# A change to a kernel

A Trainium2 kernel in raw Bass. Each change is traced through the code before it is run; then its result is given, and at the end why.

## The inputs

From the reference program:

~~~python
D_MODEL = 1024
BATCH = 1
SEQ = 256
DEPTH = 2
MOBA_HEADS = 8
HEAD_DIM = 64
MOBA_BLOCK = 256
MOBA_TOPK = 3
MOBA_Q_CHUNK = 16
MLA_HEADS = 8
MLA_Q_LORA = 384
MLA_KV_LORA = 256
MLA_NOPE = 64
MLA_ROPE = 32
MLA_V = 64
ROPE_THETA = 10000.0
DIFF_HEADS = 4
DIFF_QK = 64
DIFF_V = 2 * DIFF_QK
PLE_DIM = 256
Q_BLOCK = 128
NORM_EPS = 1e-5
NEG = -1e30
MOBA_W = MOBA_HEADS * HEAD_DIM
MLA_W = MLA_HEADS * MLA_V
DIFF_W = DIFF_HEADS * DIFF_V
DIFF_QK_W = DIFF_HEADS * 2 * DIFF_QK
IN_SIZES = (MOBA_W, MOBA_W, MOBA_W, MOBA_W,
            MLA_Q_LORA, MLA_KV_LORA, MLA_ROPE, MLA_W,
            DIFF_QK_W, DIFF_QK_W, DIFF_W, DIFF_W)
IN_WIDTH = sum(IN_SIZES)
N_BRANCH = 3
ALPHA = (2 * DEPTH) ** 0.25
BETA = (8 * DEPTH) ** -0.25
D_MIX = D_MODEL
GROUP_DIM = 64
W_A = D_MIX // 4
W_SSD = D_MIX // 2
W_CONF = D_MIX - W_A - W_SSD
A_CONV = 3
SSD_HEAD_DIM = 64
SSD_HEADS = W_SSD // SSD_HEAD_DIM
SSD_GROUPS = 2
SSD_STATE = 128
SSD_CONV = 4
SSD_CHUNK = 128
CONF_KERNEL = 31
def setup_inputs(seed=0):
    out = dict(first_inputs(seed))
    for name, value in second_inputs(seed + 1).items():
        if name != "x":
            out[name + "_2"] = value
    return out
def setup_inputs(seed=0):
    import zlib
    import numpy as np
    out = dict(_drawn_inputs(seed))
    spreads = {}
    factors = {'mla_q_norm_g': 8.0,
     'mla_kv_norm_g': 8.0,
     'diff_lambda': 2.862,
     'diff_subln_g': 8.0,
     'b_merge': 8.0,
     'conf_ln_g_2': 4.339,
     'conf_ln_b_2': 5.741,
     'norm_final_2': 8.107,
     'conv_ssd_b_2': 3.349,
     'ssd_norm_w_2': 3.432,
     'norm_ffn_2': 2.703}
    for name, (base, spread) in spreads.items():
        noise = np.random.default_rng([zlib.crc32(name.encode()), seed]).standard_normal(out[name].shape)
        drawn = base * np.exp(spread * noise) if base else spread * noise
        out[name] = __import__('jax').numpy.asarray(drawn.astype(out[name].dtype))
    for name, factor in factors.items():
        out[name] = (out[name] * factor).astype(out[name].dtype)
    return out
~~~

## The kernel

This version passes the check below. Parts that the changes do not touch are left out, as marked.

~~~python
from contextlib import ExitStack
import numpy as np
import concourse.bass as bass
from concourse import mybir
F32 = mybir.dt.float32
ACT = mybir.ActivationFunctionType
ALU = mybir.AluOpType
AX = mybir.AxisListType
P = 128
S = 256
TT = S // P
D = 1024
DT = D // P
LAYERS = 2
HEADS = 8
HD = 64
# ... lines 17 to 22 left out
EXPERTS = 8
TOP = 2
FFE = 3584
# ... lines 26 to 28 left out
SPLITS_E = 3
UNITS_E = 42
SLOT = 2048
# ... lines 32 to 41 left out
C_IDENT, C_DIST, C_MASK, C_TRI, C_MASKT, C_ROT, C_COS, C_SIN, C_LAM, C_DESC, C_IOTA, C_END = (
# ... lines 43 to 64 left out
    half = ROPE // 2
# ... lines 66 to 84 left out
    def at(self, turn, n):
        return turn * self.per + n
# ... lines 87 to 90 left out
        self.bank = [(own or {}).get(n, i % banks) for i, n in enumerate(self.names)]
# ... lines 92 to 108 left out
        before = [i for i in range(g) if self.bank[i] == self.bank[g]]
# ... lines 110 to 171 left out
def build_kernel(nc, a, out):
    ctx = ExitStack()
    with ctx:
# ... lines 175 to 180 left out
        def signal(name, per=0):
            return Signal(sem(name), per)
        bank = [ctx.enter_context(nc.psum_tensor(f"bank{i}", [P, 512], F32)) for i in range(8)]
# ... lines 184 to 190 left out
        xT = sb("xT", [P, DT, S])
# ... lines 192 to 194 left out
        sq = sb("sq", [P, DT, S])
# ... lines 196 to 198 left out
        ident = cst[:, C_IDENT:C_IDENT + P]
# ... lines 200 to 254 left out
        yeh = sb_r("result_e_high", [P, D], m0)
# ... lines 256 to 263 left out
        yel = (yel0, yel1)
# ... lines 265 to 273 left out
        over_n = m2.enter_context(nc.sbuf_tensor("over_n", [P, 4], mybir.dt.int32))
# ... lines 275 to 302 left out
        put = sb_r("put", [P, S], m2)
        hd = sb("hd", [P, 512], m2)
        hdTh = sb_r("hidden_turned_high", [P, 4, P], m2)
        hdTl = sb_r("hidden_turned_low", [P, 4, P], m2)
# ... lines 307 to 310 left out
        xgh, xgl = (xgh0, xgh1), (xgl0, xgl1)
        wlast = rs2[:, :, :].rearrange("p a s -> p (a s)")
        lsum = over[:, 3, :]
        ewh = sb_r("expert_weights_high", [P, SPLITS_E, SLOT], m2)
        ewl = sb_r("expert_weights_low", [P, SPLITS_E, SLOT], m2)
# ... lines 316 to 319 left out
        eh_done, el_done, e_used = (signal(n, UNITS_E) for n in (
# ... lines 321 to 373 left out
        def views(b, n=2):
            return bank[b][:, :].rearrange("p (t s) -> p t s", t=n)
# ... lines 376 to 402 left out
        HS = FFE // 512
# ... lines 404 to 411 left out
                return w_free.h, RING + kinds[:v + 1].count("plain")
            return lo_done.h, 2 * kinds[:v + 1].count("split")
        OVER = TOP * S // (P + 1)
        def source(name, layer, c0, cols, k):
# ... lines 416 to 423 stand in the diff
        G2 = Groups(ORDER2, full2, {"a": d2a, "v": d2v}, BANKS2)
        rt_full = signal("router_full")
        over_ready = signal("over_list_ready")
        def unit_used(eng, turn, m, s=0):
            eng.wait_ge(e_used.h, turn * UNITS_E + s * 6 + (m + 1))
        @block.sync
        def _(sp):
            sp.dma_start(cst[:, 0:P], a["cst"][:, 0:P]).then_inc(ident_in, 16)
            sp.dma_start(y[:, 0:DT, :].rearrange("p (t a) s -> p t (a s)", t=TT),
                         a["x"][0].rearrange("(t p) d -> p t d", p=P)).then_inc(x_in, 16)
            for layer in range(LAYERS):
                for u, (name, c0, cols, k) in enumerate(UNITS1[layer]):
                    sp.wait_ge(*slot_freed(layer * N_UNITS1 + u))
# ... lines 437 to 439 left out
                    sp.dma_start(unit_view(u % RING, cols, k), dram.rearrange("(k p) n -> p k n", p=P)).then_inc(
                        landed[u % RING].h, 16)
                    if layer == 0 and u == RING - 1:
                        sp.dma_start(cst[:, P:], a["cst"][:, P:]).then_inc(cst_in, 16)
            for u, unit in enumerate(units2):
                sp.wait_ge(*slot_freed(first_units + u))
                sp.dma_start(unit_view(u % RING, unit[3], unit[4]), source(*unit)).then_inc(
                    landed[u % RING].h, 16)
                if unit[0] == "w_out_2" and unit[2] == 512:
                    sp.wait_ge(full2.h, full2.at(unit[1], G2.index("z1") + 1))
                    sp.dma_start(wo3, source("w_out_2", unit[1], 768, 256, 8)).then_inc(wo3_in.h, 16)
            sp.dma_start(wr_flat, source("moe_router_2", 0, 0, 8, 8)).then_inc(router_in, 16)
            def load(turn, e, m, name, half, step, s=0):
# ... lines 453 to 459 left out
                if not (isinstance(turn, int) and turn * UNITS_E + m < RING_E):
                    sp.wait_ge(el_done.h, turn * UNITS_E + s * 6 + (m - RING_E + 1))
                sp.dma_start(view, dram.rearrange("o (k p) n -> p (o k) n", p=P)).then_inc(
                    landed_e[slot_e(m)].h, 16)
            def expert(turn, e, ahead=None, done=0):
                with sp.Fori(0, HS - 1 - done) as s:
                    for j, (name, half) in enumerate(STEP_E):
                        load(turn, e, 4 + 6 * done + j, name, half, s + (done if name == "moe_w_down_2" else done + 1), s)
                for j, (name, half) in enumerate(STEP_E):
                    if ahead is not None:
                        down = name == "moe_w_down_2"
                        load(turn, e if down else ahead, UNITS_E - 2 + j, name, half, HS - 1 if down else 0)
                if ahead is None:
                    for n in range(2):
                        load(turn, e, UNITS_E - 2 + n, "moe_w_down_2", 1 - n, HS - 1)
            FIRST_E = (("moe_w_gate_2", 0), ("moe_w_gate_2", 1), ("moe_w_up_2", 0), ("moe_w_up_2", 1))
            sp.wait_ge(full2.h, full2.at(1, G2.index("ab") + 1))
            for m in range(3):
                load(0, 0, m, *FIRST_E[m], 0)
            sp.wait_ge(full2.h, full2.at(1, G2.index("wo0") + 1))
            load(0, 0, 3, *FIRST_E[3], 0)
            sp.wait_ge(full2.h, full2.at(1, G2.index("wo1") + 1))
            load(0, 0, 4, "moe_w_gate_2", 0, 1)
            sp.wait_ge(full2.h, full2.at(1, G2.index("wo2") + 1))
# ... lines 484 to 486 left out
            expert(0, 0, 1, done=1)
            with sp.Fori(1, EXPERTS - 1) as e:
                expert(e, e, e + 1)
            expert(EXPERTS - 1, EXPERTS - 1)
            sp.wait_ge(over_ready.h, 1)
            n_over = sp.value_load(over_n[0:1, 0:1], min_val=0, max_val=OVER)
            with sp.Fori(0, OVER) as k:
                with sp.If(n_over > k):
                    e = sp.value_load(over_n[0:1, bass.ds(k + 1, 1)], min_val=0, max_val=EXPERTS - 1)
                    for m in range(4):
# ... lines 497 to 503 stand in the diff
        par2_in = signal("mixer_params_landed", 16)
        sq_ready, std_ready = signal("norm_squares", 4), signal("norm_std", 1)
        halved, diag_ready = signal("params_halved", 1), signal("conf_diagonals_ready", 1)
# ... lines 507 to 520 left out
        mo_t, mo_g, mo_h, hT_full, hT_high, hT_ready = (signal(n, HS) for n in (
# ... lines 522 to 525 left out
        put_full, put_ready = signal("gates_turned", 1), signal("gatesT_ready", 1)
        ye_high, ye_done = signal("result_e_high", 2), signal("result_e_out", 2)
        comb_full = signal("combine_full", 4)
        comb = signal("combined", 4)
# ... lines 530 to 533 left out
        last_sum, last_log, last_std, last_in = (
# ... lines 535 to 537 left out
        fin_full = signal("result_full")
        @block.tensor
        def _(pe):
            owed = [None]
            def mm(dst, w, x, start, stop, share=False):
                ins = pe.matmul(dst, w, x, start=start, stop=stop, skip_group_check=share)
                if owed[0]:
                    ins.then_inc(owed[0].h, 1)
                    owed[0] = None
                return ins
            def split_project(b, slot, lo_at, x, count):
                wh, wl = (w[:, slot, :].rearrange("p (k n) -> p k n", n=S) for w in (whi, wlo))
                for t in range(2):
                    pe.wait_ge(lo_done.h, lo_at + t)
                    cols = slice(t * P, (t + 1) * P)
# ... lines 553 to 557 left out
            def split_project_first(b, slot, lo_at, x, count, wait_high, wait_low):
                wh, wl = (w[:, slot, :].rearrange("p (k n) -> p k n", n=S) for w in (whi, wlo))
                pe.wait_ge(lo_done.h, lo_at + 1)
                for kk in range(DT):
                    if kk % 2 == 0:
                        wait_high(kk // 2)
                    for t in range(2):
                        cols = slice(t * P, (t + 1) * P)
# ... lines 566 to 575 left out
            def split_half(b, half, slot, lo_at, x, count):
                wh, wl = (w[:, slot, :].rearrange("p (k n) -> p k n", n=512) for w in (whi, wlo))
                pe.wait_ge(lo_done.h, lo_at + half)
                for t in range(2):
                    cols = slice(half * S + t * P, half * S + (t + 1) * P)
# ... lines 581 to 588 left out
            def split_values(b, slot, lo_at, x, count):
                wh, wl = (w[:, slot, :].rearrange("p (k n) -> p k n", n=S) for w in (whi, wlo))
# ... lines 591 to 612 left out
            def layer_body(layer):
# ... lines 614 to 646 left out
                def scores(n):
# ... lines 648 to 660 left out
                    def qk(m):
# ... lines 662 to 664 left out
                        part = slice(HD * (m % 2), HD * (m % 2) + HD)
# ... lines 666 to 983 left out
            def down(slot, lo_at, h_at, x):
                wh, wl = (w[:, slot, :].rearrange("p (k n) -> p k n", n=D) for w in (whi, wlo))
                for half in range(2):
# ... lines 987 to 989 left out
                    for t in range(half, DT, 2):
                        cols = slice(t * P, (t + 1) * P)
                        for kk in range(2):
                            mm(views(4 + t // 2)[:, half, :], wh[:, kk, cols], hfh[:, x, kk, :], False, False, share=True)
                            mm(views(4 + t // 2)[:, half, :], wh[:, kk, cols], hfl[:, x, kk, :], False, False, share=True)
                            ins = mm(views(4 + t // 2)[:, half, :], wl[:, kk, cols], hfh[:, x, kk, :], False, False,
                                     share=True)
# ... lines 997 to 1048 left out
            def gather(pair, part, buf, banks=(6, 7)):
                if part == 0:
                    pe.wait_ge(picked.h, picked.at(pair, 2))
                for n, b in enumerate(banks):
                    for kk in range(2):
                        k = 4 * part + 2 * n + kk
                        for t in range(TT):
                            cols = slice(k * P, (k + 1) * P)
# ... lines 1057 to 1060 left out
            def turn_places(turn, pair, buf, half):
                pe.wait_ge(picked.h, picked.at(pair, half + 1))
                pe.wait_ge(gates_in.h, gates_in.at(pair, half + 1))
                slots = slice(half * P, half * P + P)
                for t in range(TT):
                    pe.transpose(bank[5][:, t * P:(t + 1) * P], pick[:, buf, t, slots].bitcast(F32), ident)
                for t in range(TT):
                    ins = mm(bank[5][:, S:S + 2], pick[:, buf, t, slots].bitcast(F32), gsel[:, buf, t, :], t == 0,
                             t == TT - 1)
                ins.then_inc(put_full.h, 1)
            def combine(turn, js, banks):
                for j, b in zip(js, banks):
                    for t in range(2):
                        part = 2 * j + t
# ... lines 1075 to 1078 left out
            def x_of(side):
                buf, half = side
                slots = slice(half * P, half * P + P)
                return xgh[buf][:, :, slots], xgl[buf][:, :, slots]
            def project_e(turn, m, half, b, side, s=0):
                wh, wl = (w[:, m % SPLITS_E, :].rearrange("p (k n) -> p k n", n=512) for w in (ewh, ewl))
                pe.wait_ge(eh_done.h, turn * UNITS_E + s * 6 + (m + 1))
                xh_e, xl_e = x_of(side)
                for kk in range(4):
                    k = 4 * half + kk
                    mm(bank[b][:, :], xh_e[:, k, :], wh[:, kk, :], k == 0, False)
                    mm(bank[b][:, :], xl_e[:, k, :], wh[:, kk, :], False, False)
                pe.wait_ge(el_done.h, turn * UNITS_E + s * 6 + (m + 1))
                for kk in range(4):
                    k = 4 * half + kk
                    ins = mm(bank[b][:, :], xh_e[:, k, :], wl[:, kk, :], False, k == DT - 1)
                ins.then_inc(e_used.h, 1)
            def down_e(turn, m, half, s=0, first=False):
                wh, wl = (w[:, m % SPLITS_E, :].rearrange("p (k n) -> p k n", n=D) for w in (ewh, ewl))
                pe.wait_ge(eh_done.h, turn * UNITS_E + s * 6 + (m + 1))
                for kk in range(2):
                    for n in range(2):
                        cols = slice(n * 512, n * 512 + 512)
                        mm(bank[3 + n][:, :], hdTh[:, 2 * half + kk, :], wh[:, kk, cols], first and kk == 0, False,
                           share=True)
                        mm(bank[3 + n][:, :], hdTl[:, 2 * half + kk, :], wh[:, kk, cols], False, False, share=True)
                pe.wait_ge(el_done.h, turn * UNITS_E + s * 6 + (m + 1))
                for kk in range(2):
                    for n in range(2):
# ... lines 1108 to 1113 stand in the diff
                    ins = pe.transpose(bank[2][:, c * P:(c + 1) * P], hd[:, c * P:(c + 1) * P], ident)
                ins.then_inc(hT_full.h, 1)
            def first_step(turn, pair, side):
                gather(pair, 0, side[0])
                gather(pair, 1, side[0], (4, 5))
                pe.wait_ge(xgl_ready.h, xgl_ready.at(pair, 4))
                for m in range(4):
                    project_e(turn, m, m % 2, m // 2, side)
            def middle_step(turn, side, s):
                pe.wait_ge(mo_g.h, turn * HS + s + 2)
# ... lines 1124 to 1127 left out
                pe.wait_ge(hT_ready.h, turn * HS + s + 2)
# ... lines 1129 to 1131 left out
            def expert(turn, pair, side, before=None, following=None, ahead=None):
                pe.wait_ge(mo_g.h, turn * HS + 1)
# ... lines 1134 to 1136 left out
                if before is not None:
                    pe.wait_ge(ye_done.h, ye_done.at(turn, 0))
                    pe.wait_ge(put_ready.h, put_ready.at(turn, 0))
                    combine(before, (0, 1, 2), (5, 6, 7))
                project_e(turn, 6, 0, 1, side)
                pe.wait_ge(hT_ready.h, turn * HS + 1)
                down_e(turn, 7, 1, first=True)
                project_e(turn, 8, 1, 1, side)
                if before is not None:
                    pe.wait_ge(comb.h, comb.at(before, 1))
                    combine(before, (3,), (5,))
                down_e(turn, 9, 0)
                if ahead is not None:
                    if before is not None:
                        pe.wait_ge(comb.h, comb.at(before, 3))
                    gather(ahead, 0, ahead % 2)
                if ahead is not None:
# ... lines 1154 to 1165 stand in the diff
                    project_e(turn, 40, 0, 0, following)
                    turn_hidden(turn, HS - 1)
                    project_e(turn, 41, 1, 0, following)
                    project_e(turn, 42, 0, 1, following)
                    pe.wait_ge(hT_ready.h, turn * HS + HS)
                    down_e(turn, 43, 1)
# ... lines 1172 to 1181 stand in the diff
                pe.wait_ge(ye_done.h, ye_done.at(turn, 1))
                combine(turn, (0, 1), (5, 6))
                pe.wait_ge(ye_done.h, ye_done.at(turn, 2))
                combine(turn, (2, 3), (7, 0))
            first_step(0, 0, (0, 0))
            pe.wait_ge(over_ready.h, 1)
            n_over = pe.value_load(over_n[0:1, 0:1], min_val=0, max_val=OVER)
            for e in range(EXPERTS):
                at = [((n // 2) % 2, n % 2) for n in (e, e + 1)]
                expert(e, e // 2, at[0], e - 1 if e else None, at[1] if e + 1 < EXPERTS else None,
                       e // 2 + 1 if e % 2 and e + 1 < EXPERTS else None)
            with pe.Fori(0, OVER) as k:
                with pe.If(n_over > k):
                    finish(k + (EXPERTS - 1))
# ... lines 1196 to 1209 stand in the diff
                return nc.scalar.activation(dst, src, func, **kw)
            def copy(dst, src, scale=1.0):
                return nc.scalar.activation(dst, src, ACT.Copy, scale=scale)
            def split(slot, landed_at, q_slot, free, halves=(0, 1), width=P):
                act.wait_ge(landed[slot].h, landed_at)
                for t in halves:
                    if free:
                        free(t)
                    copy(half_of(whi[:, q_slot, :], t, width), half_of(ring[:, slot, :], t, width)).then_inc(
# ... lines 1219 to 1239 left out
            def drain(layer, name, dst, scale=1.0, rows=slice(0, P)):
                b = G1.wait_full(act, layer, name)
                copy(dst, views(b)[rows], scale).then_inc(dr_a.h, 1)
            def drain_ple(layer, j):
                drain(layer, f"pl{j}", pleT[:, 2 * j:2 * j + 2, :])
            def inv_std(dst, src, e, log, at_log):
                fn(dst, src, ACT.Ln, bias=eps[:, e:e + 1]).then_inc(log, 1)
# ... lines 1247 to 1250 left out
            for b in range(4):
                act.wait_ge(x0_full, b + 1)
                copy(xT[:, 2 * b:2 * b + 2, :], views(4 + b)).then_inc(x_ready.h, 2)
# ... lines 1254 to 1257 left out
            def layer_body(layer):
                def exps(n):
                    act.wait_ge(sc_max.h, sc_max.at(layer, n + 1))
                    for m in range(4):
                        fn(sc[:, m, 0:S], sc[:, m, 0:S], ACT.Exp, bias=nmax[:, m:m + 1],
                           accum_out=psum_[:, m:m + 1])
                        ins = fn(sc[:, m, S:384], sc[:, m, S:384], ACT.Exp, bias=nmax[:, 4 + m:5 + m],
                                 accum_out=psum_[:, 4 + m:5 + m])
# ... lines 1266 to 1285 left out
                def branch_high(n, c):
                    part = slice(4 * c, 4 * c + 4)
# ... lines 1288 to 1302 left out
                scale = HD ** -0.5
# ... lines 1304 to 1436 left out
                ahead = layer + 1 < LAYERS
# ... lines 1438 to 1584 left out
            def gate(step, half, b):
                act.wait_ge(ff_full.h, step)
                fn(ta[:, half], views(b), ACT.Tanh, scale=0.5).then_inc(ff_t.h, 1)
# ... lines 1588 to 1620 left out
            def high(turn, m, s=0):
                act.wait_ge(landed_e[slot_e(m)].h, turn * (16 * UNITS_E // RING_E) + s * 16 + 16 * (m // RING_E + 1))
                if not (isinstance(turn, int) and turn * UNITS_E + m < SPLITS_E):
                    unit_used(act, turn, m - SPLITS_E, s)
                copy(ewh[:, m % SPLITS_E, :], ring_e[:, slot_e(m), :]).then_inc(eh_done.h, 1)
# ... lines 1626 to 1628 left out
            fn(lg[:, :, 6, 0:1], lg[:, :, 5, 0:1], ACT.Exp).then_inc(rt_exp.h, 1)
            act.wait_ge(htok_full.h, 4)
            for n in range(4):
                copy(htokh[:, n // 2, (n % 2) * 512:(n % 2) * 512 + 512], bank[4 + n][:, :]).then_inc(htok_ready.h, 1)
            def gathered(pair, part, buf, banks=(6, 7)):
                for n, b in enumerate(banks):
                    act.wait_ge(xg_full.h, xg_full.at(pair, 2 * part + n + 1))
                    k = 4 * part + 2 * n
                    copy(xgh[buf][:, k:k + 2, :], views(b)).then_inc(xg_ready.h, 1)
# ... lines 1638 to 1650 stand in the diff
                act.wait_ge(put_full.h, put_full.at(turn, 1))
                if before is not None:
                    act.wait_ge(ye_done.h, ye_done.at(turn, 0))
                copy(gcol[:, 0:1], bank[5][:, S + half:S + half + 1])
                copy(put[:, :], bank[5][:, 0:S]).then_inc(put_ready.h, 1)
# ... lines 1656 to 1659 left out
                    high(turn, m)
            def middle_step(turn, s):
                turned(turn, s + 1)
                high(turn, 13, s)
# ... lines 1664 to 1670 stand in the diff
                high(turn, 7)
                tanh(turn, 1, 5)
                for m in range(8, 13):
                    high(turn, m)
                if ahead is not None:
                    gathered(ahead, 0, ahead % 2)
                if ahead is not None:
                    middle_step(turn, 0)
                    gathered(ahead, 1, ahead % 2)
                with act.Fori(0 if ahead is None else 1, HS - 3 if last else HS - 1) as s:
                    middle_step(turn, s)
                if not last:
                    places(turn, half, before)
                if last:
                    turned(turn, HS - 2)
                    high(turn, 37)
# ... lines 1687 to 1694 stand in the diff
            gathered_first(0)
            first_step(0)
            act.wait_ge(over_ready.h, 1)
# ... lines 1698 to 1718 stand in the diff
                act.wait_ge(last_sum.h, t + 1)
                fn(lsum[:, 3 * t + 1:3 * t + 2], lsum[:, 3 * t:3 * t + 1], ACT.Identity, scale=1.0 / D,
                   bias=eps[:, 0:1]).then_inc(last_bias.h, 1)
            for t in range(TT):
                squares(1, t, 2)
                act.wait_ge(last_sum.h, TT + t + 1)
                act.wait_ge(last_bias.h, TT)
                fn(lsum[:, 3 * t:3 * t + 1], lsum[:, 3 * t + 2:3 * t + 3], ACT.Ln, scale=1.0 / D,
# ... lines 1727 to 1732 stand in the diff
            def tt_(dst, x, z, op):
                return nc.vector.tensor_tensor(dst, x, z, op)
            def ts(dst, x, s1, s2=None, op0=ALU.mult, op1=None):
                if op1 is None:
                    return nc.vector.tensor_scalar(dst, x, s1, None, op0)
                return nc.vector.tensor_scalar(dst, x, s1, s2, op0, op1)
            def stt(dst, x, s1, z, op0, op1):
                return nc.vector.scalar_tensor_tensor(out=dst, in0=x, scalar=s1, in1=z, op0=op0, op1=op1)
# ... lines 1741 to 1745 left out
            def layer_body(layer):
# ... lines 1747 to 1785 left out
                def branch_low(n, c):
                    part = slice(4 * c, 4 * c + 4)
                    dve.wait_ge(y_high.h, y_high.at(layer, n))
                    tt_(yl[:, part, :], y[:, part, :], yh[:, part, :].bitcast(F32), ALU.subtract).then_inc(y_split.h, 1)
                def pair_low(dst, b, high, ready, done, j):
                    pair = slice(2 * j, 2 * j + 2)
                    dve.wait_ge(ready.h, ready.at(layer, j + 1))
                    tt_(dst[:, pair, :], views(b), high[:, pair, :].bitcast(F32), ALU.subtract).then_inc(done.h, 1)
                def x_low(i):
                    dve.wait_ge(xh_ready.h, xh_ready.at(layer, i + 1))
                    pair = slice(2 * i, 2 * i + 2)
# ... lines 1797 to 1827 left out
                def rope(name, dst, j):
# ... lines 1829 to 1834 left out
                    turned = rot[r, j % 2, 0:n * S].rearrange("p (t s) -> p t s", t=n)
# ... lines 1836 to 1898 left out
                for j in range(4):
                    pair = slice(2 * j, 2 * j + 2)
# ... lines 1901 to 1908 left out
            def low_part(k, n):
                dve.wait_ge(hh_ready.h, hh_ready.at(k, n + 1))
                pair = slice(2 * n, 2 * n + 2)
# ... lines 1912 to 2120 left out
            def gate_up(step, half, b):
# ... lines 2122 to 2125 left out
                stt(hf[:, half], tb[:, half], 0.5, views(b + 1), ALU.mult, ALU.mult).then_inc(ff_raw.h, 1)
# ... lines 2127 to 2129 left out
                tt_(hfl[:, half], hf[:, half], hfh[:, half].bitcast(F32), ALU.subtract).then_inc(ff_h.h, 1)
# ... lines 2131 to 2143 left out
            def low(turn, m, s=0):
                dve.wait_ge(eh_done.h, turn * UNITS_E + s * 6 + (m + 1))
                tt_(ewl[:, m % SPLITS_E, :], ring_e[:, slot_e(m), :], ewh[:, m % SPLITS_E, :].bitcast(F32),
                    ALU.subtract).then_inc(el_done.h, 1)
# ... lines 2148 to 2161 left out
            tt_(lg[:, :, 5, 0:1], lg[:, :, 4, 1:2], lg[:, :, 4, 0:1], ALU.subtract).then_inc(rt_top.h, 1)
            tt_(chosen[:, :, :], lg[:, :, 1, :], lg[:, :, 3, :], ALU.add).then_inc(rt_mask.h, 1)
            for n in range(4):
                dve.wait_ge(htok_ready.h, n + 1)
                part = slice((n % 2) * 512, (n % 2) * 512 + 512)
                tt_(htokl[:, n // 2, part], bank[4 + n][:, :], htokh[:, n // 2, part].bitcast(F32), ALU.subtract).then_inc(
# ... lines 2168 to 2173 left out
            def pick_slots(buf, half, where, e):
                tt_(pick[:, buf, :, half * P:half * P + P], slots, where[:, :, bass.ds(e, 1)].broadcast_to([P, TT, P]),
                    ALU.is_equal).then_inc(picked.h, 1)
            def pick_gates(buf, half, e):
                nc.vector.tensor_copy(gsel[:, buf, :, half:half + 1], gmat[:, :, bass.ds(e, 1)]).then_inc(gates_in.h, 1)
            def silu_gate(turn, q):
                dve.wait_ge(mo_t.h, turn * HS + (q + 1))
                stt(tb[:, 0], ta[:, 0], 1.0, views(0), ALU.add, ALU.mult).then_inc(mo_g.h, 1)
            def times_up(turn, q, m, s=0):
# ... lines 2183 to 2191 stand in the diff
                    k = slice(4 * part + 2 * n, 4 * part + 2 * n + 2)
                    tt_(xgl[buf][:, k, :], views(b), xgh[buf][:, k, :].bitcast(F32), ALU.subtract).then_inc(
                        xgl_ready.h, 1)
            def result_low(turn):
                for n in range(2):
                    dve.wait_ge(ye_high.h, ye_high.at(turn, n + 1))
                    stt(yel[n][:, :], bank[3 + n][:, :], gcol[:, 0:1], yeh[:, n * 512:n * 512 + 512].bitcast(F32),
                        ALU.mult, ALU.subtract).then_inc(ye_done.h, 1)
            def add_result(turn, j, b):
                dve.wait_ge(comb_full.h, comb_full.at(turn, j + 1))
                tt_(xT[:, 2 * j:2 * j + 2, :], xT[:, 2 * j:2 * j + 2, :], views(b), ALU.add).then_inc(comb.h, 1)
            def first_step(turn):
# ... lines 2204 to 2207 left out
                times_up(turn, 0, 3)
                low(turn, 6)
            def middle_step(turn, s):
                turned_low(turn, s + 1)
                low(turn, 13, s)
                silu_gate(turn, s + 2)
                low(turn, 14, s)
                low(turn, 15, s)
                low(turn, 16, s)
# ... lines 2217 to 2223 stand in the diff
                low(turn, 7)
                silu_gate(turn, 1)
                low(turn, 8)
                if before is not None:
                    for j in range(3):
                        add_result(before, j, 5 + j)
                low(turn, 9)
                if ahead is not None:
                    for half in range(2):
                        pick_slots(ahead % 2, half, place, 2 * ahead + half)
                low(turn, 10)
                times_up(turn, 1, 8)
                low(turn, 11)
                if before is not None:
                    add_result(before, 3, 5)
                low(turn, 12)
                if ahead is not None:
                    gathered_low(ahead, 0, ahead % 2)
                    for half in range(2):
                        pick_gates(ahead % 2, half, 2 * ahead + half)
                    middle_step(turn, 0)
                    gathered_low(ahead, 1, ahead % 2)
                with dve.Fori(0 if ahead is None else 1, HS - 3 if last else HS - 1) as s:
                    middle_step(turn, s)
                if last:
                    turned_low(turn, HS - 2)
                    low(turn, 37)
# ... lines 2251 to 2260 stand in the diff
                    add_result(turn, j, b)
            for half in range(2):
                pick_slots(0, half, place, half)
            low(0, 2)
            dve.wait_ge(rt_exp.h, 1)
            link(ts(lg[:, :, 7, 2:3], lg[:, :, 6, 0:1], 1.0, None, ALU.add))
# ... lines 2267 to 2276 left out
            ts(place2[:, :, :], place[:, :, :], -float(P), None, ALU.add)
            link(nc.vector.tensor_reduce(over[:, 2, 0:1], over[:, 0, :], AX.X, ALU.add))
            link(tt_(over[:, 0, :], over[:, 0, :], cst[:, C_DESC:C_DESC + 8], ALU.mult))
            for k in range(OVER):
                link(nc.vector.tensor_reduce(over[:, 1, 0:1], over[:, 0, :], AX.X, ALU.max))
                link(ts(over[:, 2, k + 1:k + 2], over[:, 1, 0:1], -1.0, float(EXPERTS), ALU.mult, ALU.add))
                link(stt(over[:, 0, :], over[:, 0, :], over[:, 1, 0:1], over[:, 0, :], ALU.is_lt, ALU.mult))
            ts(over_n[:, :], over[:, 2, 0:4], float(EXPERTS - 1), None, ALU.min).then_inc(over_ready.h, 1)
            first_step(0)
# ... lines 2286 to 2292 stand in the diff
                    finish(k + (EXPERTS - 1))
                    e = dve.value_load(over_n[0:1, bass.ds(k + 1, 1)], min_val=0, max_val=EXPERTS - 1)
                    turn2 = k + EXPERTS
                    for half in range(2):
                        pick_slots(0, half, place2, e)
                        pick_gates(0, half, e)
                    for m in range(3):
                        low(turn2, m)
                    gathered_low(k + PAIRS, 0, 0)
                    gathered_low(k + PAIRS, 1, 0, (4, 5))
# ... lines 2303 to 2316 stand in the diff
            nc.gpsimd.memset(eps[:, 1:2], 1e-6).then_inc(eps_set, 1)
            nc.gpsimd.memset(eps[:, 2:3], 4e-5).then_inc(eps_set, 1)
            nc.gpsimd.memset(ones[:, 0], 1.0 / D).then_inc(ones_set, 1)
            nc.gpsimd.memset(ones[:, 1], 1.0 / Q_LORA).then_inc(ones_set, 1)
# ... lines 2321 to 2325 left out
            def low(slot, q_slot, hi_at, width=P):
                for t in range(2):
                    pool.wait_ge(hi_done.h, hi_at + t)
                    nc.gpsimd.tensor_tensor(half_of(wlo[:, q_slot, :], t, width), half_of(ring[:, slot, :], t, width),
                                            half_of(whi[:, q_slot, :], t, width).bitcast(F32), ALU.subtract).then_inc(
# ... lines 2331 to 2372 left out
            for i in range(7):
                n = 1 << i
                pool.dma_start(wlast[n:2 * n, :], wlast[0:n, :]).then_inc(last_in.h, 16)
# ... lines 2376 to 2382 left out
def kernel(**inputs):
# ... lines 2384 to 2394 left out
    last = np.broadcast_to(v["norm_final_2"][None], (LAYERS, D))
# ... lines 2396 to 2409 left out
~~~

## The check

Each version is built for the chip and then run in the instruction-level simulator with its race detector on. The run must end, and the outputs must be finite and agree with the reference within bounds. A version can fail by a data race, a semaphore race, a deadlock, NaN or inf, wrong values, a read of memory that it has not written, or a refusal by the build. The simulator fills memory that was never written with NaN and refuses most reads of bytes that still belong to an earlier tile. The race detector takes semaphore waits and drains, with what follows from them, as order. Queue order serves between TensorE's matmuls and transposes, except in the row-tile case below; on another engine it does not order a compute instruction's write after an earlier compute instruction's read, whatever the distance. It also counts as data races, when nothing orders them, two engines on one PSUM bank and 32-partition quadrant, reads included; two matmuls from different row tiles of one tiling mode into one bank and quadrant; and two Pool instructions in which different Q7 cores both read or both write the same 16 partitions, the cores being counted from each operand's start partition. A wait on an engine's compute instruction covers its earlier compute instructions. Most reads of SBUF or PSUM bytes last written under another tensor's name are refused, padding included.

## Change 1, to the kernel above

~~~diff
--- before.py
+++ after.py
@@ -416,8 +416,13 @@
             if name in ("ffn_w_down_2",):
                 return a[name][layer, c0:c0 + k * P, :].rearrange("(k p) n -> p k n", p=P)
             return a[name][layer, 0:k * P, c0:c0 + cols].rearrange("(k p) n -> p k n", p=P)
+        X_BANKS = (0, 6, 1, 7)
+        def end_turned(buf):
+            return tuple(w[1 - buf][:, 0:2, :].rearrange("p a (c n) -> p (a c) n", n=P) for w in (xgh, xgl))
         block = ctx.enter_context(nc.Block())
         out_full, out_done = signal("out_rows_ready"), sem("out_written")
+        out_last = signal("last_out_row_ready")
+        half_down, weighted = signal("last_down_first_half"), signal("result_weighted")
         full2 = signal("group2_full", len(ORDER2))
         d2a = signal("drained2_by_scalar", sum(o == "a" for _, o in ORDER2))
         d2v = signal("drained2_by_vector", sum(o == "v" for _, o in ORDER2))
@@ -497,7 +502,10 @@
                         load(k + EXPERTS, e, m, *FIRST_E[m], 0)
                     expert(k + EXPERTS, e)
             for n in range(4):
-                sp.wait_ge(out_full.h, n + 1)
+                if n < 3:
+                    sp.wait_ge(out_full.h, n + 1)
+                else:
+                    sp.wait_ge(out_last.h, 1)
                 sp.dma_start(out[0, n // 2 * P:(n // 2 + 1) * P, n % 2 * 512:n % 2 * 512 + 512],
                              h[:, 2 * n:2 * n + 2, :].rearrange("p a s -> p (a s)")).then_inc(out_done, 16)
             sp.wait_ge(out_done, 16 * 4)
@@ -1108,6 +1116,48 @@
                         ins = mm(bank[3 + n][:, :], hdTh[:, 2 * half + kk, :], wl[:, kk, n * 512:n * 512 + 512],
                                  False, False, share=True)
                 ins.then_inc(e_used.h, 1)
+            def down_across(turn, m, half, between, s=0):
+                wh, wl = (w[:, m % SPLITS_E, :].rearrange("p (k n) -> p k n", n=D) for w in (ewh, ewl))
+                pe.wait_ge(eh_done.h, turn * UNITS_E + s * 6 + (m + 1))
+                for kk in range(2):
+                    for n in range(2):
+                        cols = slice(n * 512, n * 512 + 512)
+                        mm(bank[3 + n][:, :], hdTh[:, 2 * half + kk, :], wh[:, kk, cols], False, False, share=True)
+                        mm(bank[3 + n][:, :], hdTl[:, 2 * half + kk, :], wh[:, kk, cols], False, False, share=True)
+                between()
+                pe.wait_ge(el_done.h, turn * UNITS_E + s * 6 + (m + 1))
+                for kk in range(2):
+                    for n in range(2):
+                        ins = mm(bank[3 + n][:, :], hdTh[:, 2 * half + kk, :], wl[:, kk, n * 512:n * 512 + 512],
+                                 False, False, share=True)
+                ins.then_inc(e_used.h, 1)
+            def down_end(turn, m, half, turned, by_columns):
+                th, tl = turned
+                wh, wl = (w[:, m % SPLITS_E, :].rearrange("p (k n) -> p k n", n=D) for w in (ewh, ewl))
+                pe.wait_ge(eh_done.h, turn * UNITS_E + (m + 1))
+                if not by_columns:
+                    for kk in range(2):
+                        for n in range(2):
+                            cols = slice(n * 512, n * 512 + 512)
+                            mm(bank[3 + n][:, :], th[:, 2 * half + kk, :], wh[:, kk, cols], False, False, share=True)
+                            mm(bank[3 + n][:, :], tl[:, 2 * half + kk, :], wh[:, kk, cols], False, False, share=True)
+                    pe.wait_ge(el_done.h, turn * UNITS_E + (m + 1))
+                    for kk in range(2):
+                        for n in range(2):
+                            ins = mm(bank[3 + n][:, :], th[:, 2 * half + kk, :], wl[:, kk, n * 512:n * 512 + 512],
+                                     False, False, share=True)
+                    ins.then_inc(e_used.h, 1)
+                    return
+                for n in range(2):
+                    cols = slice(n * 512, n * 512 + 512)
+                    for kk in range(2):
+                        mm(bank[3 + n][:, :], th[:, 2 * half + kk, :], wh[:, kk, cols], False, False, share=True)
+                        mm(bank[3 + n][:, :], tl[:, 2 * half + kk, :], wh[:, kk, cols], False, False, share=True)
+                    if n == 0:
+                        pe.wait_ge(el_done.h, turn * UNITS_E + (m + 1))
+                    for kk in range(2):
+                        ins = mm(bank[3 + n][:, :], th[:, 2 * half + kk, :], wl[:, kk, cols], False, False, share=True)
+                    ins.then_inc((half_down if n == 0 else e_used).h, 1)
             def turn_hidden(turn, q):
                 pe.wait_ge(mo_h.h, turn * HS + (q + 1))
                 for c in range(4):
@@ -1154,12 +1204,12 @@
                     middle_step(turn, side, 0)
                     pe.wait_ge(xgl_ready.h, xgl_ready.at(ahead, 2))
                     gather(ahead, 1, ahead % 2)
-                with pe.Fori(0 if ahead is None else 1, HS - 2) as s:
+                with pe.Fori(0 if ahead is None else 1, HS - 2 if following is not None else HS - 3) as s:
                     middle_step(turn, side, s)
-                if before is not None:
-                    pe.wait_ge(comb.h, comb.at(before, 4))
-                turn_places(turn, pair, *side)
                 if following is not None:
+                    if before is not None:
+                        pe.wait_ge(comb.h, comb.at(before, 4))
+                    turn_places(turn, pair, *side)
                     if ahead is not None:
                         pe.wait_ge(xgl_ready.h, xgl_ready.at(ahead, 4))
                     pe.wait_ge(mo_g.h, turn * HS + HS)
@@ -1172,10 +1222,21 @@
                     project_e(turn, 44, 1, 1, following)
                     down_e(turn, 45, 0)
                 else:
-                    turn_hidden(turn, HS - 1)
+                    pe.wait_ge(mo_g.h, turn * HS + HS - 1)
+                    project_e(turn, 34, 0, 0, side)
+                    turn_hidden(turn, HS - 2)
+                    project_e(turn, 35, 1, 0, side)
+                    project_e(turn, 36, 0, 1, side)
+                    pe.wait_ge(hT_ready.h, turn * HS + HS - 1)
+                    down_e(turn, 37, 1)
+                    project_e(turn, 38, 1, 1, side)
+                    down_across(turn, 39, 0, lambda: turn_hidden(turn, HS - 1))
+                    if before is not None:
+                        pe.wait_ge(comb.h, comb.at(before, 4))
+                    turn_places(turn, pair, *side)
                     pe.wait_ge(hT_ready.h, turn * HS + HS)
-                    down_e(turn, 40, 1)
-                    down_e(turn, 41, 0)
+                    down_end(turn, 40, 1, end_turned(side[0]), False)
+                    down_end(turn, 41, 0, end_turned(side[0]), True)
             def finish(turn):
                 pe.wait_ge(comb.h, comb.at(turn, 0))
                 pe.wait_ge(put_ready.h, put_ready.at(turn, 1))
@@ -1196,14 +1257,22 @@
                     pe.wait_ge(comb.h, comb.at(k + EXPERTS, 0))
                     first_step(k + EXPERTS, k + PAIRS, (0, 0))
                     expert(k + EXPERTS, k + PAIRS, (0, 0))
-            finish(n_over + (EXPERTS - 1))
+            last_turn = n_over + (EXPERTS - 1)
+            pe.wait_ge(comb.h, comb.at(last_turn, 0))
             for half in range(2):
-                pe.wait_ge(comb.h, comb.at(n_over + (EXPERTS - 1), 2 * half + 2))
                 for t in range(TT):
                     for kk in range(4):
-                        ins = pe.transpose(bank[1 + 2 * half + t][:, kk * P:(kk + 1) * P],
-                                           xT[:, 4 * half + kk, t * P:(t + 1) * P], ident)
-                    ins.then_inc(fin_full.h, 1)
+                        pe.transpose(bank[X_BANKS[2 * half + t]][:, kk * P:(kk + 1) * P],
+                                     xT[:, 4 * half + kk, t * P:(t + 1) * P], ident)
+            pe.wait_ge(put_ready.h, put_ready.at(last_turn, 1))
+            for half in range(2):
+                pe.wait_ge(ye_done.h, ye_done.at(last_turn, half + 1))
+                for t in range(TT):
+                    b = X_BANKS[2 * half + t]
+                    mm(bank[b][:, :], put[:, t * P:(t + 1) * P], yeh[:, half * 512:half * 512 + 512], False, False,
+                       share=True)
+                    mm(bank[b][:, :], put[:, t * P:(t + 1) * P], yel[half][:, :], False, True, share=True).then_inc(
+                        fin_full.h, 1)
         @block.scalar
         def _(act):
             def fn(dst, src, func, **kw):
@@ -1638,13 +1707,16 @@
             def tanh(turn, q, m, s=0):
                 unit_used(act, turn, m, s)
                 fn(ta[:, 0], views(0), ACT.Tanh, scale=0.5).then_inc(mo_t.h, 1)
-            def turned(turn, q):
+            def turned(turn, q, to=hdTh[:, :, :]):
                 act.wait_ge(hT_full.h, turn * HS + (q + 1))
-                copy(hdTh[:, :, :], views(2, 4)).then_inc(hT_high.h, 1)
-            def result(turn, m):
-                unit_used(act, turn, m)
+                copy(to, views(2, 4)).then_inc(hT_high.h, 1)
+            def result(turn, m, ends=None):
                 act.wait_ge(put_ready.h, put_ready.at(turn, 1))
                 for n in range(2):
+                    if ends is not None and n == 0:
+                        act.wait_ge(half_down.h, ends)
+                    else:
+                        unit_used(act, turn, m)
                     fn(yeh[:, n * 512:n * 512 + 512], bank[3 + n][:, :], ACT.Identity, scale=gcol[:, 0:1]).then_inc(
                         ye_high.h, 1)
             def places(turn, half, before):
@@ -1664,7 +1736,7 @@
                 tanh(turn, s + 2, 11, s)
                 for m in range(14, 19):
                     high(turn, m, s)
-            def expert(turn, half, before=None, last=False, ahead=None):
+            def expert(turn, half, before=None, last=False, ahead=None, buf=0):
                 if before is not None:
                     result(before, UNITS_E + 3)
                 turned(turn, 0)
@@ -1687,8 +1759,8 @@
                     tanh(turn, HS - 1, 35)
                     for m in range(38, UNITS_E):
                         high(turn, m)
+                    turned(turn, HS - 1, end_turned(buf)[0])
                     places(turn, half, before)
-                    turned(turn, HS - 1)
             def gathered_first(pair):
                 gathered(pair, 0, 0)
                 gathered(pair, 1, 0, (4, 5))
@@ -1698,21 +1770,21 @@
             n_over = act.value_load(over_n[0:1, 0:1], min_val=0, max_val=OVER)
             for e in range(EXPERTS):
                 expert(e, e % 2, e - 1 if e else None, e + 1 == EXPERTS,
-                       e // 2 + 1 if e % 2 and e + 1 < EXPERTS else None)
+                       e // 2 + 1 if e % 2 and e + 1 < EXPERTS else None, (e // 2) % 2)
             with act.Fori(0, OVER) as k:
                 with act.If(n_over > k):
-                    result(k + (EXPERTS - 1), UNITS_E - 1)
+                    result(k + (EXPERTS - 1), UNITS_E - 1, k + 1)
                     for m in range(3):
                         high(k + EXPERTS, m)
                     gathered_first(k + PAIRS)
                     first_step(k + EXPERTS)
                     expert(k + EXPERTS, 0, last=True)
-            result(n_over + (EXPERTS - 1), UNITS_E - 1)
+            result(n_over + (EXPERTS - 1), UNITS_E - 1, n_over + 1)
             act.preload_act_table_set(LOG_EXP)
             def squares(half, t, to):
                 n = 2 * half + t
                 act.wait_ge(fin_full.h, n + 1)
-                fn(sq[:, 2 * n:2 * n + 2, :], views(1 + n), ACT.Square, accum_out=lsum[:, 3 * t + to:3 * t + to + 1]).then_inc(
+                fn(sq[:, 2 * n:2 * n + 2, :], views(X_BANKS[n]), ACT.Square, accum_out=lsum[:, 3 * t + to:3 * t + to + 1]).then_inc(
                     last_sum.h, 1)
             for t in range(TT):
                 squares(0, t, 0)
@@ -1727,6 +1799,9 @@
                    bias=lsum[:, 3 * t + 1:3 * t + 2]).then_inc(last_log.h, 1)
                 act.wait_ge(last_log.h, t + 1)
                 fn(lsum[:, 3 * t:3 * t + 1], lsum[:, 3 * t:3 * t + 1], ACT.Exp, scale=-0.5).then_inc(last_std.h, 1)
+            act.wait_ge(last_std.h, TT)
+            act.wait_ge(weighted.h, 4)
+            fn(h[:, 6:8, :], h[:, 6:8, :], ACT.Copy, scale=lsum[:, 3:4]).then_inc(out_last.h, 1)
         @block.vector
         def _(dve):
             link_at = [0, 0]
@@ -2183,9 +2258,9 @@
                 dve.wait_ge(mo_g.h, turn * HS + (q + 1))
                 unit_used(dve, turn, m, s)
                 tt_(hd[:, :], tb[:, 0].rearrange("p t s -> p (t s)"), bank[1][:, :], ALU.mult).then_inc(mo_h.h, 1)
-            def turned_low(turn, q):
+            def turned_low(turn, q, to=(hdTh[:, :, :], hdTl[:, :, :])):
                 dve.wait_ge(hT_high.h, turn * HS + (q + 1))
-                tt_(hdTl[:, :, :], views(2, 4), hdTh[:, :, :].bitcast(F32), ALU.subtract).then_inc(hT_ready.h, 1)
+                tt_(to[1], views(2, 4), to[0].bitcast(F32), ALU.subtract).then_inc(hT_ready.h, 1)
             def gathered_low(pair, part, buf, banks=(6, 7)):
                 for n, b in enumerate(banks):
                     dve.wait_ge(xg_ready.h, xg_ready.at(pair, 2 * part + n + 1))
@@ -2217,7 +2292,7 @@
                 times_up(turn, s + 2, 14, s)
                 low(turn, 17, s)
                 low(turn, 18, s)
-            def expert(turn, before=None, last=False, ahead=None):
+            def expert(turn, before=None, last=False, ahead=None, buf=0):
                 if before is not None:
                     result_low(before)
                 turned_low(turn, 0)
@@ -2251,10 +2326,10 @@
                     silu_gate(turn, HS - 1)
                     low(turn, 38)
                     low(turn, 39)
+                    times_up(turn, HS - 1, 38)
                     low(turn, 40)
-                    times_up(turn, HS - 1, 38)
+                    turned_low(turn, HS - 1, end_turned(buf))
                     low(turn, 41)
-                    turned_low(turn, HS - 1)
             def finish(turn):
                 dve.wait_ge(comb.h, comb.at(turn, 0))
                 for j, b in enumerate((5, 6, 7, 0)):
@@ -2286,7 +2361,8 @@
             dve.wait_ge(over_ready.h, 1)
             n_over = dve.value_load(over_n[0:1, 0:1], min_val=0, max_val=OVER)
             for e in range(EXPERTS):
-                expert(e, e - 1 if e else None, e + 1 == EXPERTS, e // 2 + 1 if e % 2 and e + 1 < EXPERTS else None)
+                expert(e, e - 1 if e else None, e + 1 == EXPERTS, e // 2 + 1 if e % 2 and e + 1 < EXPERTS else None,
+                       (e // 2) % 2)
             with dve.Fori(0, OVER) as k:
                 with dve.If(n_over > k):
                     result_low(k + (EXPERTS - 1))
@@ -2303,14 +2379,18 @@
                     first_step(turn2)
                     expert(turn2, last=True)
             result_low(n_over + (EXPERTS - 1))
-            finish(n_over + (EXPERTS - 1))
             dve.wait_ge(last_in.h, 16 * 7)
-            for t in range(TT):
-                dve.wait_ge(last_std.h, t + 1)
-                for half in range(2):
+            for half in range(2):
+                for t in range(TT):
                     n = 2 * t + half
-                    stt(h[:, 2 * n:2 * n + 2, :].rearrange("p a s -> p (a s)"), bank[1 + 2 * half + t][:, :], lsum[:, 3 * t:3 * t + 1],
-                        wlast[:, half * 512:half * 512 + 512], ALU.mult, ALU.mult).then_inc(out_full.h, 1)
+                    dve.wait_ge(fin_full.h, 2 * half + t + 1)
+                    tt_(h[:, 2 * n:2 * n + 2, :].rearrange("p a s -> p (a s)"), bank[X_BANKS[2 * half + t]][:, :],
+                        wlast[:, half * 512:half * 512 + 512], ALU.mult).then_inc(weighted.h, 1)
+            dve.wait_ge(weighted.h, 4)
+            for n in range(3):
+                dve.wait_ge(last_std.h, n // 2 + 1)
+                part = h[:, 2 * n:2 * n + 2, :].rearrange("p a s -> p (a s)")
+                ts(part, part, lsum[:, 3 * (n // 2):3 * (n // 2) + 1]).then_inc(out_full.h, 1)
         @block.gpsimd
         def _(pool):
             nc.gpsimd.memset(eps[:, 0:1], 1e-5).then_inc(eps_set, 1)
~~~

### Trace

1. The hunks in order.
   - Shared names: `X_BANKS = (0, 6, 1, 7)`, `end_turned(buf)` over `xgh`/`xgl` of the other buffer, and signals `out_last`, `half_down`, `weighted`.
   - sync: output row 3 waits on `out_last`, rows 0 to 2 on `out_full`.
   - tensor: adds `down_across` and `down_end`. In `expert` without `following`, the loop stops at `HS - 3` and step 4 is unrolled (units 34 to 39), with `turn_places` moved later. The ending puts transposes of `xT` into `X_BANKS`, then adds `put` times `yeh`/`yel` matmuls.
   - scalar: `turned` gets a destination, `result` waits on `half_down`, `squares` reads `X_BANKS`, and a final scaled copy writes `h[:, 6:8]`.
   - vector: `turned_low` gets destinations, `times_up(…, 38)` moves before `low(40)`, and the last `finish` goes. The products with `wlast` now wait on `fin_full`, then are scaled in SBUF.

2. Unit numbering in the unrolled step. `HS = 3584 // 512 = 7`. Trips s = 0..3 use units 10 to 33, so s = 4 must use 34 to 39. `mo_g` at `turn*HS + s + 2` gives +6 = `HS - 1`, and `hT_ready` gives +6 as well. The printed lines match, and units 40 and 41 follow. No count is off.

3. Does `down_across` deadlock? `turn_hidden(6)` waits for `mo_h` at +7. Vector issues `low(38)`, `low(39)`, `times_up(6, 38)`. The last needs `e_used` at 39, given by `project_e(38)`, which needs only `low(38)`. Scalar's `high(41)` needs unit 38 used, and `turned` follows it. Vector's `turned_low` comes after `low(40)`. Tensor then waits for `put`-side `comb.at(before, 4)`, already incremented by `add_result(before, 3)`, and for `hT_ready`. No cycle.

4. Bank 2 and the hidden operands. Transposes of step 6 overwrite bank 2, whose step 5 readers are covered by `hT_ready` at `HS - 1`, waited before `down_e(37)`. The low matmuls of unit 39 still read `hdTh` after the transposes, but the new data goes to `end_turned`, so `hdTh` is not overwritten. That suspicion closes.

5. `end_turned` storage. For e = 7, `side` is (1, 1), and scalar and vector get `(7 // 2) % 2 = 1`. All three pick buffer 0. `[P, 2, 256]` becomes `[P, 4, 128]`, equal to `views(2, 4)`. Buffer 0's last readers were the matmuls of e = 5, earlier on the tensor queue than the `hT_full` increment. In an overflow turn the side is (0, 0) with default `buf=0`, so buffer 1 is used, idle since e = 7. The next gather into buffer 0 is written after `xg_full`, whose matmul follows `down_end`. Closed.

6. `half_down`. Only turns without `following` increment it: turn 7 makes it 1, turn k + 8 makes it k + 2. `result(k + 7, …, k + 1)` and the last `n_over + 1` match. Reading bank 3 while tensor writes bank 4 is two different banks. `e_used` still gets one increment for unit 41, with n = 1. Closed.

7. Are `X_BANKS` free before the final transposes? Bank 0 was read by `tanh` and `silu_gate(6)`, bank 1 by `times_up(6)`; all lie behind the `mo_h` wait in `turn_hidden(6)`. Banks 6 and 7 lie behind `comb.at(last_turn, 0)`, or `xgl_ready` in an overflow turn. With `n_over = 0`, the count is 4 * 7 = 28, the seven combined turns. Closed.

8. Do the later matmuls add onto the transposes? Four `pe.transpose` calls fill one bank, 128 columns each, then `mm(…, False, False, share=True)` writes all 512 columns. `turn_hidden` transposes into the same bank 2 columns every step and gets fresh values, so those fp32 transposes presumably carry `first_mm`. The Trainium skill's PSUM page says `first_mm` clears the written bits of the whole 2 KiB bank in the quadrants written. Then after kk = 3 only columns 384 to 511 keep the bit, and the matmul would overwrite columns 0 to 383, dropping the residual. The flags inside `transpose` are not printed, so this is a likely fault rather than a settled one.

9. Who reads the four final banks, and in what order? Tensor increments `fin_full` after each of its four closing matmuls, banks 0, 6, 1, 7. Scalar in `squares`: `act.wait_ge(fin_full.h, n + 1)` then `fn(sq[…], views(X_BANKS[n]), ACT.Square, …)`. Vector: `dve.wait_ge(fin_full.h, 2 * half + t + 1)` then `tt_(h[…], bank[X_BANKS[2 * half + t]][:, :], wlast[…], ALU.mult)`. At half = 0, t = 0 both wait for `fin_full` at 1 and both read bank 0 on all four quadrants.

10. Is there another order between those two reads? Vector's earlier waits are `result_low`, which waits for `ye_high`, an increment from scalar's `result` before `squares`, and `last_in`, from the Pool DMAs that double `wlast`. Neither covers a `squares` instruction. `last_std` is waited only in the later loop over n, after all four bank reads. In the other direction, `squares` waits for `fin_full`; scalar's wait on `weighted` stands after all squares. So neither read is ordered before the other, for each of the four banks. In the old code vector waited for `last_std` before it read the bank, which followed the squares; that order left with the removed loop.

11. Does read against read matter? The same PSUM page says a ScalarE read paired with a VectorE read on one bank and quadrant raises `PSUM_COLLISION`. The check also counts reads. So step 9 is a bank conflict with no order on any schedule, whatever the timing.

12. The remaining tail. `weighted` reaches 4 before the in-place scalings. Scalar's scaling of `h[:, 6:8]` waits for `weighted` 4 and `last_std` TT, vector's three rows for `last_std` 1, 1, 2. Row 3 goes to `out_last`, so no two engines share a semaphore's increments. Closed.

13. Weighing. Steps 9 to 11 give scalar and vector unordered on each of banks 0, 6, 1, 7, reported while the run is under way. Step 8 would show as wrong values only when outputs are compared, and depends on unprinted flags. The forecast is a data race by PSUM bank conflict between `squares` and the products with `wlast`.

Verdict before the run: it fails with a data race (chance of passing: 4 in 100).

### Result

The version failed with a data race.

~~~text
PsumBankConflict: PSUM bank conflict (core 0): Activation READ(bank0) and the earlier DVE READ(bank0) both use PSUM bank 0, partitions 0-31, and nothing orders them: the earlier instruction is DVE instruction #1412 and engine Activation is only synchronized with DVE instructions through #1410.
Prior Instruction I-17481 : DVE TensorTensor wait:S[result_full]>=1 out=[dt.float32@h_set:[[2048, 128], [1, 512]]] in=[dt.float32@bank0_set:[[512, 128], [1, 512]], dt.float32@rs2_set:[[1024, 128], [1, 512]]] op=AluOpType.mult  update:S[result_weighted]++1
Current Instruction I-14951 : ACT Activation wait:S[result_full]>=1 out=[dt.float32@sq_set:[[2048, 128], [1, 512]], dt.float32@over_set+24:[[32, 128], [1, 1]]] in=[dt.float32@bank0_set:[[512, 128], [1, 512]], 0, 1, 0] func=ActivationFunctionType.Square  update:S[last_squares]++1
~~~

## Trying a fix

Steps 9 to 11 found it: DVE #1412 and the Activation `Square` share `result_full` at 1 and bank 0; synchronization reaches only #1410. `last_sum` orders all four pairs without stalling `squares`. Step 8's likely bit clearing is mended too: identity matmuls start each bank once, keeping the residual.

~~~diff
--- before.py
+++ after.py
@@ -1263,6 +1263,6 @@
                 for t in range(TT):
                     for kk in range(4):
-                        pe.transpose(bank[X_BANKS[2 * half + t]][:, kk * P:(kk + 1) * P],
-                                     xT[:, 4 * half + kk, t * P:(t + 1) * P], ident)
+                        mm(bank[X_BANKS[2 * half + t]][:, kk * P:(kk + 1) * P],
+                           xT[:, 4 * half + kk, t * P:(t + 1) * P], ident, kk == 0, False, share=True)
             pe.wait_ge(put_ready.h, put_ready.at(last_turn, 1))
             for half in range(2):
@@ -2384,5 +2384,5 @@
                 for t in range(TT):
                     n = 2 * t + half
-                    dve.wait_ge(fin_full.h, 2 * half + t + 1)
+                    dve.wait_ge(last_sum.h, 2 * half + t + 1)
                     tt_(h[:, 2 * n:2 * n + 2, :].rearrange("p a s -> p (a s)"), bank[X_BANKS[2 * half + t]][:, :],
                         wlast[:, half * 512:half * 512 + 512], ALU.mult).then_inc(weighted.h, 1)
~~~

Square n raises `last_sum` to n + 1 after its own `fin_full` wait, so each product follows both the matmul and the square on its bank. Scalar waits on `weighted` only after all squares, so no cycle arises. The identity matmuls clear bits once per bank, and the later columns overwrite and stay marked for accumulation. The remaining risks are the mixed operand types in one bank and a tail fault not yet reached. A pass is likely. Chance of passing: 82 in 100.

The patched version passed the check.

The run confirms that the patched version passes; it was not run on a chip. The `last_sum` wait cures the bank conflict and puts each vector product after the square of its own bank, and so after scalar's instructions before that square; later squares may still overlap the product. The identity matmuls replace the transposes on a guess about flags inside `pe.transpose`, which are not printed. No run tested either hunk alone, so whether the identity matmuls were needed is not proven.

## Why change 1 failed

Before the change vector read a bank only after `dve.wait_ge(last_std.h, t + 1)`, which follows the squares of that t. The change moved that wait to the later scaling in `h`.

The deciding rule comes from the check's statement: two engines on one bank and quadrant need an order, reads included. The Trainium skill's PSUM page measured such a ScalarE and VectorE read pair on trn2 raising `PSUM_COLLISION`, mostly with wrong data, so on a chip the kernel could return wrong values when the two reads overlap.

The trace in hindsight. The forecast was right, and steps 9 to 11 decided it. One phrase of step 5 is too broad: buffer 1 is idle since e = 7 only for the first overflow turn, since a later one finds there the `end_turned` data of the overflow turn before it. That data's readers are the matmuls of `down_end` and, before them through the `hT_ready` wait, vector's `turned_low`; `down_end` is earlier on the tensor queue than the next `hT_full` increment that `turned` waits for, so the conclusion stands. The runs leave step 8 open: the flags inside `pe.transpose` are not printed, and the failing run stopped at the conflict. The patched version replaces those calls with matmuls that start at `kk == 0`, so it does not have the doubtful pattern. Step 2 counts units 10 to 33 through a tensor `middle_step` that is partly left out.

To carry over. When a change moves one engine's access to a PSUM bank ahead of the wait that ordered it against another engine's access to the same bank and quadrant, check that something still orders the two, in either direction, even if both are reads. That both wait for the same producer count does not order them.
